# A change to a kernel

A Trainium2 kernel in Tile. Each change is traced through the code before it is run; then its result is given, and at the end why.

## The inputs

From the reference program:

~~~python
D_MODEL = 1024
BATCH = 1
SEQ = 1024
DEPTH = 2
DEC_BATCH = 8
DEC_SEQ = 4
PAST_LEN = 8192
PAGE_SIZE = 128
N_A_LAYERS = DEPTH // 2
N_B_LAYERS = DEPTH - N_A_LAYERS
GROUP_SIZE = 16
N_GROUPS = D_MODEL // GROUP_SIZE
STATE_N = 64
HEAD_DIM = 64
N_HEADS = D_MODEL // HEAD_DIM
N_KV_HEADS = 4
Q_PER_KV = N_HEADS // N_KV_HEADS
WINDOW = 128
D_FF = 4 * D_MODEL
EPS = 1e-6
DT_MIN = 1e-3
DT_MAX = 1e-1
F32 = jnp.float32
kernel_name = "yoco_s5_swa_sink_decoder_step"
_drawn_inputs = setup_inputs
def setup_inputs(seed: int = 0) -> dict:
    key = jax.random.key(seed)
    ks = jax.random.split(key, 32)
    def nrm(k, shape, scale):
        return jax.random.normal(k, shape, F32) * scale
    n_idx = jnp.arange(STATE_N, dtype=F32)
    a_shape = (N_A_LAYERS, N_GROUPS, STATE_N)
    return {
        "x_prompt": nrm(ks[0], (BATCH, SEQ, D_MODEL), 1.0),
        "x_sample": nrm(ks[1], (DEC_BATCH, DEC_SEQ, D_MODEL), 1.0),
        "state_ssm_re": nrm(ks[2], (N_A_LAYERS, DEC_BATCH, N_GROUPS, STATE_N), 0.5),
        "state_ssm_im": nrm(ks[3], (N_A_LAYERS, DEC_BATCH, N_GROUPS, STATE_N), 0.5),
        "cache_k": nrm(ks[4], (DEC_BATCH, WINDOW, N_KV_HEADS, HEAD_DIM), 1.0),
        "cache_v": nrm(ks[5], (DEC_BATCH, WINDOW, N_KV_HEADS, HEAD_DIM), 1.0),
        "norm_mix": 1.0 + nrm(ks[6], (DEPTH, D_MODEL), 0.02),
        "norm_ffn": 1.0 + nrm(ks[7], (DEPTH, D_MODEL), 0.02),
        "ssm_a_re": -0.5 + nrm(ks[8], a_shape, 0.01),
        "ssm_a_im": math.pi * n_idx + nrm(ks[9], a_shape, 0.01),
        "ssm_log_dt": jax.random.uniform(ks[10], (N_A_LAYERS, N_GROUPS), F32,
                                         minval=math.log(DT_MIN), maxval=math.log(DT_MAX)),
        "ssm_b_re": nrm(ks[11], (N_A_LAYERS, N_GROUPS, STATE_N, GROUP_SIZE), (2 * GROUP_SIZE) ** -0.5),
        "ssm_b_im": nrm(ks[12], (N_A_LAYERS, N_GROUPS, STATE_N, GROUP_SIZE), (2 * GROUP_SIZE) ** -0.5),
        "ssm_c_re": nrm(ks[13], (N_A_LAYERS, N_GROUPS, GROUP_SIZE, STATE_N), (2 * STATE_N) ** -0.5),
        "ssm_c_im": nrm(ks[14], (N_A_LAYERS, N_GROUPS, GROUP_SIZE, STATE_N), (2 * STATE_N) ** -0.5),
        "ssm_d": nrm(ks[15], (N_A_LAYERS, D_MODEL), 0.5),
        "ssm_w_glu": nrm(ks[16], (N_A_LAYERS, D_MODEL, 2 * D_MODEL), D_MODEL ** -0.5),
        "kv_norm": 1.0 + nrm(ks[17], (D_MODEL,), 0.02),
        "w_kv": nrm(ks[18], (D_MODEL, 2 * N_KV_HEADS * HEAD_DIM), D_MODEL ** -0.5),
        "k_norm": 1.0 + nrm(ks[19], (HEAD_DIM,), 0.02),
        "w_q": nrm(ks[20], (N_B_LAYERS, D_MODEL, N_HEADS * HEAD_DIM), D_MODEL ** -0.5),
        "q_norm": 1.0 + nrm(ks[21], (N_B_LAYERS, HEAD_DIM), 0.02),
        "attn_sinks": nrm(ks[22], (N_B_LAYERS, N_HEADS), 0.5),
        "w_o": nrm(ks[23], (N_B_LAYERS, N_HEADS * HEAD_DIM, D_MODEL), (N_HEADS * HEAD_DIM) ** -0.5),
        "w_up": nrm(ks[24], (DEPTH, D_MODEL, D_FF), D_MODEL ** -0.5),
        "w_down": nrm(ks[25], (DEPTH, D_FF, D_MODEL), D_FF ** -0.5),
    }
def setup_inputs(seed=0):
    import zlib
    import numpy as np
    out = dict(_drawn_inputs(seed))
    spreads = {}
    factors = {'ssm_a_re': 14.255, 'kv_norm': 2.865, 'k_norm': 2.827, 'q_norm': 8.0, 'attn_sinks': 8.0}
    for name, (base, spread) in spreads.items():
        noise = np.random.default_rng([zlib.crc32(name.encode()), seed]).standard_normal(out[name].shape)
        drawn = base * np.exp(spread * noise) if base else spread * noise
        out[name] = __import__('jax').numpy.asarray(drawn.astype(out[name].dtype))
    for name, factor in factors.items():
        out[name] = (out[name] * factor).astype(out[name].dtype)
    return out
~~~

## The kernel

This version passes the check below. Parts that the changes do not touch are left out, as marked.

~~~python
import math
from contextlib import ExitStack
import numpy as np
from concourse import mybir
import concourse.bass as bass
F=mybir.dt.float32; R=mybir.dt.float32r; I32=mybir.dt.int32
AF=mybir.ActivationFunctionType; OP=mybir.AluOpType
P=128; D=1024; NT=1056; NB=352; NH=528; KT=8; DFF=4096; EPS=1e-6
G=64; LC=8; NCH=128
SLOT=2176
TOK=[128*j for j in range(8)]+[NT-P]
NEG=-1e30
# ... lines 13 to 40 left out
class Core:
    def __init__(self, ctx, tc, I, consts):
# ... lines 43 to 47 left out
        self.x=[g.tile([P,NT],F,name=f"x{i}",tag=f"x{i}") for i in range(KT)]
# ... lines 49 to 52 left out
        self.ident=self.cst[:,0:128]
# ... lines 54 to 56 left out
        self.sink=self.sm(16); self.nsink=self.sm(16); self.sinkS=self.sm(4); self.nsinkS=self.sm(4)
        self.gqk=self.sm(2)
        self.gcol=g.tile([P,48],F,name="gcol")
        self.ex=g.tile([P,1216],F,name="ex"); self.ex2=g.tile([P,256],F,name="ex2")
        self.accs=g.tile([P,2*NT],F,name="accs"); self.acc=self.accs[:,0:NT]; self.sqx=self.accs[:,NT:2*NT]
# ... lines 62 to 68 left out
        self.ones=self.cs[:,0:1]; self.halfpi=self.cs[:,1:2]; self.mhalf=self.cs[:,2:18]
        self.ntq=0
        self.rtok=self.sm(9)
        self.wi=0; self.wfree=None
    def psum(self, **tags):
        self.pools.close()
        self.pp={t:self.pools.enter_context(self.tc.tile_pool(name="ps_"+t,bufs=n,space=bass.MemoryType.PSUM,reuse_waits="tile")) for t,n in tags.items()}
    auxtag="aux"
    def bank(self, tag=None):
        tag=tag or self.auxtag
        return self.pp[tag].tile([P,512],F,name="b_"+tag,tag="b_"+tag)
    def slot(self, i, dt=F, shape=(P,SLOT)):
# ... lines 81 to 83 left out
    def hl(self, i):
        return self.slot(i,R,(P,2,NT))
    def new_rt(self):
        self.rt=self.g.tile([P,2464],F,name="rt",tag="rt")
        self.rbc=self.rt[:,0:NT]; self.tqa=self.rt[:,NT:2464]
        self.tq=[self.tqa[:,i*NB:(i+1)*NB] for i in range(4)]
    def sm(self,n):
        a=self.small[:,self.nsm:self.nsm+n]; self.nsm+=n; assert self.nsm<=248; return a
    def load(self, i, ap, kt, m):
        t=self.wt(i,F,(P,kt,m))
        self.nc.sync.dma_start(t,ap)
        return t
    def split(self, i, raw, gam=None, eng=None):
        nc=self.nc; kt,m=raw.shape[1],raw.shape[2]
        hi=self.wt(3+i,R,(P,kt,m)); lo=self.wt(6+i,R,(P,kt,m))
        if gam is None:
            nc.scalar.copy(hi,raw)
            (eng or nc.vector).tensor_tensor(lo,raw,hi.bitcast(F),op=OP.subtract)
        else:
            for k in range(kt):
                nc.scalar.mul(hi[:,k,:],raw[:,k,:],gam[:,k:k+1])
            for k in range(kt):
                nc.vector.scalar_tensor_tensor(lo[:,k,:],raw[:,k,:],gam[:,k:k+1],hi[:,k,:].bitcast(F),op0=OP.mult,op1=OP.subtract)
        return hi,lo
    def prep(self, jobs):
        raws={}; ws={}; wid={}; lru=[0,1,2]
        at={}
        for i,j in enumerate(jobs):
            if j.get('w') is None: continue
            c=j.get('wid',lru[0]); lru.remove(c); lru.append(c); wid[i]=c
            at.setdefault(i-j.get('la',3),[]).append((0,i))
            at.setdefault(i-j.get('sa',2),[]).append((1,i))
        def loads(k):
            for o,i in at.get(k,[]):
                if o==0: raws[i]=self.load(wid[i],*jobs[i]['w'])
        def splits(k):
            for o,i in at.get(k,[]):
                if o==1: ws[i]=self.split(wid[i],raws.pop(i),jobs[i].get('gam'),jobs[i].get('eng'))
        return jobs,ws,loads,splits
    def run(self, st):
        jobs,ws,loads,splits=st
        prev=None
        for i,j in enumerate(jobs):
# ... lines 127 to 131 left out
            prev=j['mm'](ws.pop(i,None))
        if prev is not None: prev()
    def acc_tile(self):
        return [self.bank("acc") for _ in range(3)]
    late=()
    def mm_tile(self, ps, hi, lo, c0, X, start=True, stop=True, mid=None, kts=None, K=None):
        nc=self.nc; K=K or len(X)
        for k in (kts if kts is not None else range(K)):
            if self.late and k: self.late.pop(0)()
            if len(self.late)>4: self.late.pop(0)()
            if mid is not None: mid(k)
            x=X[k]
            for part,w in ((0,hi),(1,hi),(0,lo)):
                wk=w[:,k,c0:c0+P]
                for nb in range(3):
                    nc.tensor.matmul(ps[nb][:,:NB],wk,x[:,part,nb*NB:(nb+1)*NB],
                        start=start and k==0 and part==0 and w is hi, stop=stop and k==K-1 and w is lo)
    def mm_last(self, ps, hi, lo, c0, X):
        for nb in range(3):
            for k,x in enumerate(X):
                if self.late and k: self.late.pop(0)()
                for part,w in ((0,hi),(1,hi),(0,lo)):
                    self.nc.tensor.matmul(ps[nb][:,:NB],w[:,k,c0:c0+P],x[:,part,nb*NB:(nb+1)*NB],start=k==0 and part==0 and w is hi,stop=k==len(X)-1 and w is lo)
# ... lines 155 to 169 left out
    def xsq(self, x, first, tmp=None):
        nc=self.nc; tmp=self.sqx if tmp is None else tmp
        if first: nc.scalar.square(self.acc,x)
        else:
            nc.scalar.square(tmp,x)
            nc.vector.tensor_tensor(self.acc,self.acc,tmp,op=OP.add)
    def rms_tok(self):
        nc=self.nc
        ps=self.bank()
        for j in range(9):
            nc.tensor.matmul(ps[:,j:j+1],self.acc[:,TOK[j]:TOK[j]+P],self.ones,start=True,stop=True)
        return self.rstd(ps)
    def rstd(self, ps):
        nc=self.nc; r=self.rtok
        nc.vector.tensor_scalar(r,ps[:,:9],1.0/D,EPS,op0=OP.mult,op1=OP.add)
        nc.gpsimd.tensor_tensor(r,r,self.mhalf[:,:9],op=OP.pow)
        return r
    def bcast_tok(self, r, dst):
        nc=self.nc
        for j0,n in ((0,4),(4,4),(8,1)):
            ps=self.bank()
            for j in range(j0,j0+n):
                nc.tensor.transpose(ps[:,(j-j0)*P:(j-j0+1)*P],r[:,j:j+1].to_broadcast([P,P]),self.ident)
            if n>1: nc.scalar.copy(dst[:,j0*P:(j0+n)*P],ps)
            else: nc.scalar.copy(dst[:,1024:1056],ps[:,96:128])
    def s_ops(self, gam, xd, B):
        nc=self.nc; V=nc.vector; A=nc.scalar; mult,add,sub=OP.mult,OP.add,OP.subtract
        op=[{} for _ in range(4)]; Z=lambda:None
        lo=lambda m: self.x[m][:,0:NH]; up=lambda m: self.x[m][:,NH:NT]
        sc={}
        def two(i):
            t=self.slot(i,R); return [t[:,1088*u:1088*u+NT].rearrange("p (a n) -> p a n",a=2) for u in range(2)]
        def xt(m): return self.g.tile([P,2,NH],R,name=f"xo{m}",tag=f"x{m}")
        def hi(j,n,dst,src,g=None):
            op[j][n]=dst
            if g is None: A.copy(dst[:,0],src)
            else: A.mul(dst[:,0],src,g)
            def low():
                if g is None: V.tensor_tensor(dst[:,1],src,dst[:,0].bitcast(F),op=sub)
                else: V.scalar_tensor_tensor(dst[:,1],src,g,dst[:,0].bitcast(F),op0=mult,op1=sub)
            return low
        ga=lambda j: gam[:,2*j:2*j+1]; gb=lambda j: gam[:,2*j+1:2*j+2]
        stt=V.scalar_tensor_tensor
        def diff(j): V.tensor_tensor(sc[j][0],up(2*j),lo(2*j),op=sub)
        def gx(j): A.mul(sc[j][1],up(2*j+1),gb(j))
        def s2(j): stt(sc[j][2],sc[j][0],ga(j),sc[j][1],op0=mult,op1=sub)
        def s4(j): stt(sc[j][0],lo(2*j+1),gb(j),sc[j][2],op0=mult,op1=add)
        def s3(j): stt(sc[j][2],up(2*j),ga(j),sc[j][1],op0=mult,op1=sub)
        def own(j):
            l=[hi(j,'3',xt(2*j+1),sc[j][1]),hi(j,'4',xt(2*j),sc[j][0])]
            for f in l: f()
        def full(j,t12,b,t3):
            diff(j); l5=hi(j,'5',t12[1],sc[j][0],ga(j)); gx(j); l1=hi(j,'1',b[0],lo(2*j),ga(j))
            s2(j); l5(); l6=hi(j,'6',t12[0],sc[j][2]); l2=hi(j,'2',b[1],lo(2*j+1),gb(j))
            l1(); s4(j); l6(); l2(); s3(j); l7=hi(j,'7',t3,sc[j][2]); own(j); l7()
        def ready(m):
            self.xsq(self.x[m],m==0)
            nc.sync.dma_start(xd[m],self.x[m])
            if m==1:
                Z.e=self.g.tile([P,592],F,name="exb",tag="exb")[:,0:NH]
                for j in range(4): sc[j]=[self.ex[:,0:NH],self.ex[:,NH:2*NH],Z.e]
                Z.h=two(12); full(0,two(10),two(B[0]),Z.h[0])
            if m==3: full(1,two(11),two(B[1]),Z.h[1])
        def free(k):
            if k==0:
                t=two(8); diff(2); l5=hi(2,'5',t[1],sc[2][0],ga(2)); gx(2); s2(2); l5(); l6=hi(2,'6',t[0],Z.e); s4(2); l6(); s3(2)
            if k==1:
                t=two(B[2]); l=[hi(2,'1',t[0],lo(4),ga(2)),hi(2,'2',t[1],lo(5),gb(2))]
                for f in l: f()
                own(2)
            if k==2: Z.b=two(B[3]); hi(3,'1',Z.b[0],lo(6),ga(3))()
            if k==3: Z.h=two(1); hi(2,'7',Z.h[0],Z.e)()
            if k==4: Z.t=two(3); diff(3); hi(3,'5',Z.t[1],sc[3][0],ga(3))()
        def late(n):
            if n==0: l2=hi(3,'2',Z.b[1],lo(7),gb(3)); gx(3); s2(3); l6=hi(3,'6',Z.t[0],Z.e); l2(); s4(3); l6()
            if n==1: s3(3); own(3); hi(3,'7',Z.h[1],Z.e)()
        def part(m,a,b,p):
            if (m,'b') not in sc:
                if m//2 not in sc: sc[m//2]=two(B[m//2])
                sc[m,'b']=op[m//2]['12'[m%2]]=sc[m//2][m%2]
            self.xpart(self.x[m][:,a:b],sc[m,'b'][:,:,a:b],gam[:,m:m+1],p)
        def begin(E):
# ... lines 252 to 272 stand in the diff
        op,ready,free,late=sops[:4]
        hd=self.dp.tile([32,P,NT],F,name="hd")
        wv=w_up.rearrange("(j a k) m -> a k j m",a=2,k=P)
        raw={}; sets={}; S={}
        def load(p):
            ts=[self.wt(0,F,(P,4,256)),self.wt(2,F,(P,4,256))] if p%2==0 else [self.wt(1,F,(P,4,256)),Z.E[0].rearrange("p (j m) -> p j m",j=4)]
            for a in range(2): nc.sync.dma_start(ts[a],wv[a][:,:,256*p:256*p+256])
            raw[p]=ts
        ORD0='1256473'; ORD='1265743'
        def prep(p,n):
            r1,r2=raw[p]; i=(ORD if p else ORD0).index(n)
            w=self.wt(TAG[i],R,(P,2,4,P)) if i!=2 else Z.w6
            a11,a21,a12,a22=r1[:,:,0:P],r1[:,:,P:256],r2[:,:,0:P],r2[:,:,P:256]
            if n in '56' and (p,1) not in S:
                S[p,1]=Z.s[0]; V.tensor_tensor(Z.s[0],a21,a22,op=OP.add)
            if n=='1': src=a11
            if n=='2': src=a12
            if n=='4': src=a22
            if n=='5': src=Z.s[0]
            if n=='6': src=Z.s[1]; V.tensor_tensor(src,a11,Z.s[0],op=OP.subtract)
            if n=='7': src=Z.s[2]; V.tensor_tensor(src,a21,a11,op=OP.subtract)
            if n=='3': src=Z.s[3]; V.tensor_tensor(src,a12,Z.s[1],op=OP.add)
            A.copy(w[:,0],src)
            V.tensor_tensor(w[:,1],src,w[:,0].bitcast(F),op=OP.subtract)
            sets[p,n]=w
        def prod(p,n,js,bank,start,stop,mid=None):
            w=sets[p,n]
            for j in js:
                if mid: mid(j)
                o=op[j][n]
                for part,q in ((0,0),(1,0),(0,1)):
                    for h in range(2):
                        T.matmul(bank[:,h,0:264],w[:,q,j,:],o[:,part,264*h:264*h+264],start=start and j==js[0] and part==0 and q==0,stop=stop and j==js[-1] and q==1,skip_group_check=True)
        v2=lambda ap: ap.rearrange("p (h n) -> p h n",h=2)
        ns=[0,0]
        def tot(a,bank):
            s=self.tqa[:,NH*(ns[0]%2):NH*(ns[0]%2)+NH]; ns[0]+=1
            V.tensor_tensor(v2(s),v2(a),bank[:,:,0:264],op=OP.add); return s
        def emit(s,p,i,h):
            V.scalar_tensor_tensor(s,s,0.0,self.rbc[:,NH*h:NH*h+NH],op0=OP.max,op1=OP.mult)
            q=Z.st[ns[1]%4]; ns[1]+=1
            A.square(q,s); nc.sync.dma_start(hd[2*p+i][:,NH*h:NH*h+NH],q)
        c1,u2,u3=self.sqx[:,0:NH],self.sqx[:,NH:NT],self.ex[:,0:NH]
        def room(k):
            if k==5: t=self.slot(R3[0]); Z.E=[t[:,0:1024],t[:,1088:2112]]; Z.f=[t]
            if k==6: Z.w6=self.slot(R3[1],R)[:,0:1024].rearrange("p (a j m) -> p a j m",a=2,j=4)
            if k==7:
                t=self.slot(R3[2]); Z.E+=[t[:,0:1024]]; Z.f+=[t]
                if att: sops[4].begin(Z.f)
                Z.st=[t[:,1088+NH*i:1088+NH*i+NH] for i in range(2)]+[self.ex[:,NH:2*NH],sops[4].e]
            if k in (5,7): Z.s=[e[:,512*i:512*i+512].rearrange("p (j m) -> p j m",j=4) for e in Z.E[1:3] for i in range(2)]
            if k==6 and not att: prep(0,'5')
        def pair(p):
            b={}
            def q(n): b[n]=self.pp["q"].tile([P,2,512],F,name="b_q",tag="b_q"); return b[n]
            def slot(n):
# ... lines 329 to 342 stand in the diff
                    if n=='5': prod(p,'5',range(4),q('5'),True,True,(lambda j: self.rms_tok() if j==0 else None) if p==0 and not att else None)
                    if n=='4a': prod(p,'4',(0,1),q('4'),True,True)
                    if n=='4b':
                        prod(p,'4',(2,3),b['4'],False,True)
                        def f():
                            emit(b['s'],p,0,0); emit(b['s2'],p,1,1); emit(tot(u3,b['4']),p,1,0)
                        return f
                    if n=='4':
                        prod(p,'4',range(4),q('4'),True,True)
                        return lambda: emit(tot(u3,b['4']),p,1,0)
                    if n=='6':
                        prod(p,'6',range(4),b['A'],False,True)
                        return lambda: A.copy(v2(u2),b['A'][:,:,0:264])
                    if n=='7':
                        prod(p,'7',range(4),b['A'],False,True,(lambda j: self.bcast_tok(self.rtok,self.rbc) if j==2 else None) if p==0 else None)
                        def f():
                            A.copy(v2(u3),b['A'][:,:,0:264])
                            b['s2']=tot(u3,b['5'])
                            if p: emit(b['s2'],p,1,1)
                        return f
                    if n=='3':
                        prod(p,'3',range(4),b['5'],False,True)
# ... lines 365 to 373 stand in the diff
                    lambda: prep(0,'7'),lambda: prep(0,'3'),lambda: prep(1,'1'),lambda: prep(1,'2')]
                return [dict(mm=slot(n),**({'mid':f} if f else {})) for n,f in zip(('1','2a','5','2b','6','4a','7','4b','3'),mids)]
            def mid(i):
                def f():
                    if i==1 and p<15: load(p+1)
                    if i==2 and p==15: hload(0)
                    if i>4 and p==15: hsplit(0,2*i-10); hsplit(0,2*i-9)
                    if i<5: prep(p,ORD[i+2])
                    elif p<15: prep(p+1,ORD[i-5])
                return f
            return [dict(mm=slot(n),mid=mid(i)) for i,n in enumerate(ORD)]
        hs={}
        def hload(e):
            hs[e]=[self.hl(i) for i in (OD if e%2 else EV)]
            for k in range(4): nc.sync.dma_start(hs[e][k][:,1,:].bitcast(F),hd[4*e+k])
        def xload(m):
            self.x[m]=self.g.tile([P,NT],F,name=f"x{m}",tag=f"x{m}"); nc.sync.dma_start(self.x[m],xd[m])
        def hsplit(e,k):
            t=hs[e][k]; r=t[:,1,:].bitcast(F)
            A.copy(t[:,0,:],r); V.tensor_tensor(t[:,1,:],r,t[:,0,:].bitcast(F),op=OP.subtract)
        def down(e,mp):
            def mm(w):
                pss=[self.acc_tile(),self.acc_tile()]
                if e==0 and mp==0: pss.reverse()
                def ev(j):
                    m=2*mp+j
                    for nb in range(3):
                        xn=self.nb(self.x[m],nb)
                        V.tensor_tensor(xn,xn,pss[j][nb][:,:NB],op=OP.add)
# ... lines 403 to 407 left out
            def mid():
                if e==0 and mp==0:
                    self.psum(aux=2,acc=6)
# ... lines 411 to 417 left out
        for e in range(8):
            for mp in range(4): jobs.append(down(e,mp))
        return jobs,dict(load=lambda: load(0),prep=lambda: (prep(0,'1'),prep(0,'2')),free=lambda k: (free(k),room(k)),room=room)
    def ssm(self, out_p, out_s, early):
        nc=self.nc; I=self.I; V=nc.vector; A=nc.scalar; PL=nc.gpsimd; T=nc.tensor
        self.psum(aux=8)
        S=self.Ss=[self.slot(i) for i in range(13)]; W=[self.wt(i) for i in range(9)]; X=self.x; ident=self.ident
        mult,add,sub=OP.mult,OP.add,OP.subtract
# ... lines 426 to 449 left out
        ex=self.ex
        ap9=pc(ex,0,576).rearrange("p (c g t) -> p c g t",c=2,g=32)
        Shi=pc(ex,576,512).rearrange("p (c b g) -> p c b g",c=2,b=8)
        Hf=pc(ex,1088,64).rearrange("p (c g) -> p c g",c=2)
        rho8=pc(ex,1152,32); rp=pc(ex,1184,8); Dg=pc(ex,1192,8); ssq=pc(ex,1200,9)
# ... lines 455 to 477 left out
        for i,a in enumerate([I['norm_mix'][0:1,:],I['ssm_d'],I['norm_ffn'][0:1,:],I['kv_norm'].unsqueeze(0),I['norm_mix'][1:2,:],I['norm_ffn'][1:2,:]]):
# ... lines 479 to 495 left out
        def samples():
            A.activation(X[0][32:64,0:1024],xs,AF.Square,accum_out=ssq[32:64,8:9])
            V.tensor_scalar(ssq[32:64,8:9],ssq[32:64,8:9],1.0/D,EPS,op0=mult,op1=add)
# ... lines 499 to 504 left out
        pb=self.bank()
        T.transpose(pb[:,64:96],ldb,ident[:32,:32])
        T.transpose(pb[:,0:32],W0[0:32,0:128],ident[:32,:32])
        T.transpose(pb[:,32:64],W0[0:32,128:256],ident[:32,:32])
        pr=W[3]
        are=pc(pr,0,32); aim=pc(pr,32,32); ldt=pc(pr,64,32); dt=pc(pr,96,32)
        V.tensor_copy(pr[:,0:96],pb[:,0:96])
        psB=[self.bank() for _ in range(2)]
        for c in range(2):
            for e in range(16):
                T.transpose(psB[c][:,e*32:(e+1)*32],nat[c][:,e::16],ident[:32,:32])
# ... lines 516 to 518 left out
        def vexp(dst,src,n,t):
# ... lines 520 to 522 left out
            return [lambda: ts(r,src,88.0,-87.0,op0=OP.min,op1=OP.max),
                lambda: ts(k,r,1.4426950408889634,MAG,op0=mult,op1=add),
                lambda: ts(k,k,MAG,None,op0=sub),
                lambda: stt(r,k,-0.693359375,r,op0=mult,op1=add),
                lambda: stt(r,k,2.12194440e-4,r,op0=mult,op1=add),
                lambda: ts(k,k,127.0,None,op0=add),
                lambda: ts(q,r,cf[0],None,op0=mult),
                lambda: V.tensor_copy(ki,k)]+[lambda c=c: stt(q,q,c,r,op0=add,op1=mult) for c in cf[1:2]]+[
                lambda: ts(ki,ki,23,None,op0=OP.logical_shift_left)]+[lambda c=c: stt(q,q,c,r,op0=add,op1=mult) for c in cf[2:]]+[
                lambda: stt(dst,q,1.0,kf,op0=add,op1=mult)]
# ... lines 533 to 540 left out
        A1=[lambda: ts(th[:,1,:],th[:,0,:],8.0,None,op0=mult),
# ... lines 542 to 544 left out
            lambda: ts(kk,thf,1.0/(2*math.pi),MAG,op0=mult,op1=add),
            lambda: ts(kk,kk,MAG,None,op0=sub)]
        A1+=[lambda c=c,src=src: stt(rr,kk,-c,src,op0=mult,op1=add) for c,src in ((c1,thf),(c2,rr),(c3,rr))]
        A1+=[lambda: ts(rr,rr,3.1415925,-3.1415925,op0=OP.min,op1=OP.max),
# ... lines 549 to 551 left out
            lambda: V.tensor_tensor(w1,w1,w2,op=add),
            lambda: V.reciprocal(w1,w1)]
        A2=[lambda: ts(xx[:,32:64],xx[:,0:32],8.0,None,op0=mult)]+vexp(mg,xx,64,X[5])
        while A1 or A2:
            for l in (A1,A2):
                if l: l.pop(0)()
        sn=pc(W[6],0,256).rearrange("p (j g) -> p j g",j=8); cn=pc(W[6],256,256).rearrange("p (j g) -> p j g",j=8)
        A.activation(pc(W[6],0,256),rr,AF.Sin)
        A.activation(pc(W[6],256,256),ra,AF.Sin,scale=-1.0,bias=self.halfpi)
        samples()
        for r in range(8):
            A.activation(X[0][:,0:1024],x_t[r//2][:,r%2,:],AF.Square,accum_out=ssq[:,r:r+1])
        V.tensor_copy(rho8,mg[:,32:64])
        def cmul(eng,o,a,b,t):
# ... lines 566 to 570 left out
            eng.tensor_tensor(o[1],o[1],t[1],op=add)
# ... lines 572 to 583 left out
        pt=[pt0,pt1]
        for lo,j in ((2,2),(4,3),(8,4)): grow(PL,B16,lo,lo,sd(j),pt)
        grow(PL,A8,2,2,sd(6),pt)
        f=pc(pr,512,64).rearrange("p (c g) -> p c g",c=2)
        V.tensor_scalar(nr,ab[0],-1.0,None,op0=add)
        V.tensor_tensor(w3,ab[1],aim,op=mult)
        V.tensor_tensor(w2,nr,are,op=mult)
        V.tensor_tensor(w4,ab[1],are,op=mult)
        V.tensor_tensor(nr,nr,aim,op=mult)
        V.tensor_tensor(w2,w2,w3,op=add)
        V.tensor_tensor(w4,w4,nr,op=sub)
# ... lines 595 to 601 left out
        V.tensor_scalar(rp,ssq[:,0:8],1.0/D,EPS,op0=mult,op1=add)
# ... lines 603 to 605 left out
        grow(PL,A8,4,4,sd(7),pt)
# ... lines 607 to 609 left out
        psC=[self.bank() for _ in range(2)]
        for c in range(2):
            for e in range(16):
                T.transpose(psC[c][:,e*32:(e+1)*32],nat[2+c][:,e*128:e*128+128],ident[:32,:32])
            A.activation(Cq[:,c].rearrange("p g e -> p e g"),psC[c].rearrange("p (e g) -> p e g",e=16),AF.Copy,scale=1.0-2.0*c)
        pb=self.bank()
        T.transpose(pb[:,0:48],gr,ident[:48,:48])
        A.copy(self.gcol,pb[:,0:48])
        PL.memset(H_[:,:,:,8:9],0.0)
        def prelude2():
# ... lines 620 to 629 left out
            for c in range(2):
                for h in range(2):
                    T.transpose(pb[:,(2*c+h)*128:(2*c+h+1)*128],hn[:,c,h,:],ident)
# ... lines 633 to 643 left out
        def s1_p(ft,eng=PL,t=None):
            gs=gsl(ft); t=[a[:,0:448].rearrange("p (g t e) -> p g t e",g=4,t=7) for a in t or pt]
# ... lines 646 to 648 left out
        def s1_p0():
            gs=gsl(0); b=[self.bank() for _ in range(2)]
# ... lines 651 to 659 left out
            tt(p0,p0,t[0],op=sub); tt(p1,p1,t[1],op=add)
        def s1_e(ft,eng=PL,t=None):
            gs=gsl(ft); t=[a[:,0:448].rearrange("p (g t e) -> p g t e",g=4,t=7) for a in t or pt]
            E=E_[ft%2]
# ... lines 664 to 666 left out
        def s1_q(ft):
# ... lines 668 to 678 left out
            V.tensor_tensor(q0,q0,t0,op=add)
# ... lines 680 to 684 left out
        def s1_U(ft):
            U=U_[ft%2]
            for h in range(2):
                pb=self.bank()
                for i in range(4):
                    g=4*h+i
                    T.transpose(pb[:,i*128:i*128+128],uf[:,g,:,:],ident)
                A.copy(U[:,4*h:4*h+4,8:136],v3(pb,4))
            pb=self.bank(); p0=32*(ft%4)
            for g in range(8):
                T.transpose(pb[:,g*16:g*16+16],xsb[ft//4][p0:p0+16,g,:],ident[p0:p0+16,p0:p0+16])
# ... lines 696 to 702 left out
        def s1_K2(ft):
            pb=kb.pop(ft); k=Kd[ft%2]
            V.scalar_tensor_tensor(k[:,112:128],self.mask16,Dg[:,ft:ft+1],pb[:,0:16],op0=mult,op1=add)
# ... lines 706 to 710 left out
        def s1_PT(ft):
            PT=PT_[ft%2]
            for h in range(2):
                pb=self.bank()
                pv=pb.rearrange("p (a g c n) -> p a g c n",a=2,g=2,c=2)
                for a in range(2):
                    for c in range(2):
                        T.transpose(pv[:,a,:,c,:],P_[:,c,2*h+a,:,:],ident)
# ... lines 719 to 732 left out
        def s2_rot(ft,part):
            E=E_[ft%2]; Er,Ei=E[:,0],E[:,1]; tt=V.tensor_tensor
            t0,t1=[t[:,0:512].rearrange("p (g k) -> p g k",g=4) for t in (dt0,dt1)]
            s=sp[ft]; Sr,Si=[s[:,c].rearrange("p (g k) -> p g k",g=4) for c in range(2)]
            if part:
                for c in range(2):
                    for gp in range(4):
                        z=s[:,c,128*gp:128*gp+128]
                        V.tensor_tensor_scan(z,rho8[:,4*ft+gp:4*ft+gp+1].to_broadcast([P,128]),z,0.0,mult,add)
# ... lines 742 to 791 left out
        self.psum(aux=3,s=2,c=1)
# ... lines 793 to 809 left out
        self.psum(aux=5,acc=3); self.new_rt()
# ... lines 811 to 840 left out
    def glu(self, w, final, tail, rest, states, last):
        nc=self.nc; I=self.I
        def first(wt):
            ps=self.g0=self.acc_tile(); done=[0]
# ... lines 845 to 864 left out
        def job(i):
            m=i//2; gate=i%2==0
            def mm(wt):
                if i==15: pg=self.acc_tile()
                ps=self.g0 if i==0 else self.acc_tile() if i!=14 else None
# ... lines 870 to 903 left out
    def kvq(self, X, qs, vs, out):
# ... lines 905 to 911 left out
        def norm(dst,g,sq):
# ... lines 913 to 925 left out
            def bc(i):
                j0,n=((0,4),(4,4),(8,1))[i]
                pb=self.bank()
                for j in range(j0,j0+n):
                    T.transpose(pb[:,(j-j0)*P:(j-j0+1)*P],self.scb[:,j,:],self.ident)
# ... lines 931 to 933 left out
            return [lambda: A.square(sq(),dst()),ms,spread]+[lambda i=i: bc(i) for i in range(3)]
        nrm=[]
        sc={}
        def norm_row(dst,g):
            if not sc:
                t=self.slot(qs[3],R)
                sc['hi']=t[:,0:NT]; sc['lo']=t[:,NT:2*NT]; sc['b']=self.g.tile([P,592],R,name="exb",tag="exb")[:,0:P]
                A.copy(sc['b'].rearrange("p (h n) -> p h n",h=2),self.bones.unsqueeze(2).to_broadcast([P,2,64]))
            e=self.ex
            rs=[e[:,64:416],e[:,768:1120]]; us=[e[:,416:768],self.tq[3],self.tq[2]]
            def lo(i):
                V.tensor_tensor(self.nb(sc['lo'],i),self.tq[i],self.nb(sc['hi'],i).bitcast(F),op=OP.subtract)
            def sq():
                for i in range(3):
                    d=self.nb(dst(),i)
                    A.square(self.nb(sc['hi'],i),d); PL.tensor_tensor(self.tq[i],d,d,op=OP.mult)
                for i in range(3): lo(i)
            pbs=[None]*3
            def a(i):
                pb=pbs[i]=self.bank()[:,:NB]; r=rs[i%2]; u=us[i]
                T.matmul(pb,sc['b'],self.nb(sc['hi'],i),start=True,stop=False)
                T.matmul(pb,sc['b'],self.nb(sc['lo'],i),start=False,stop=True)
                A.activation(r,pb,AF.Ln,scale=1.0/64,bias=self.epsc)
                A.activation(r,r,AF.Exp,scale=-0.5)
                A.square(u,r)
            def b(i):
                r=rs[i%2]; u=us[i]
                V.scalar_tensor_tensor(u,pbs[i],64*EPS,u,op0=OP.add,op1=OP.mult)
# ... lines 962 to 969 left out
            return [sq,both((a,0),),both((a,1),(b,0)),both((b,1),(a,2)),both((b,2),(c,0)),both((c,1),(c,2))]
        self.pend=pend
        k0=[]
        def tile(dst,g,w,gam,kt=None,old=False,last=False):
            def mm(wt):
                ps=self.acc_tile()
                def mid(k):
                    if kt==1:
                        if k==1: self.rms_tok()
                        if k==4: self.bcast_tok(self.rtok,self.rbc)
                    if k>3 and nrm: nrm.pop(0)()
                    if last and self.early and k: self.early.pop(0)()
                self.mm_tile(ps,wt[0],wt[1],0,X,mid=mid)
                def evac_n():
                    rest=nrm[:] if kt is None else []
                    if rest: nrm.clear()
                    for nb in range(3): V.tensor_tensor(self.nb(dst(),nb),ps[nb][:,:NB],self.nb(self.rbc,nb),op=OP.mult)
                    for f in rest: f()
                    nrm.extend(norm_row(dst,g))
                    if kt!=1: nrm.pop(0)()
                def evac():
                    while nrm: nrm.pop(0)()
                    for nb in range(3): A.copy(self.nb(dst(),nb),ps[nb][:,:NB])
                    pend.extend(norm(dst,g,(lambda: self.sq7) if last else (lambda: self.tqa[:,0:NT])))
                if kt==0: A.preload_act_table_set('natural_log_exp_and_others'); k0.append(evac_n); return None
                if kt==1: k0.pop()()
# ... lines 996 to 998 left out
        def vjob(h):
            def mm(wt):
                vps.append(wt)
# ... lines 1002 to 1004 left out
                def ev(j):
                    o=ob[j//2][:,(j%2)*256:(j%2)*256+256]
                    A.mul(self.v[:,j,:] if j<8 else self.vw,o,self.rtok[:,j:j+1])
                for j in range(9):
                    if j%2==0: ob.append(self.bank("acc"))
                    o=ob[-1][:,(j%2)*256:(j%2)*256+256]
                    for k in range(8):
                        x=X[k]; hi,lo=vps[k//4]
                        xh=x[:,0,TOK[j]:TOK[j]+P]; xl=x[:,1,TOK[j]:TOK[j]+P]
                        T.matmul(o,xh,hi[:,k%4,:],start=k==0,stop=False)
                        T.matmul(o,xh,lo[:,k%4,:],start=False,stop=False)
                        T.matmul(o,xl,hi[:,k%4,:],start=False,stop=k==7)
                    if j and nrm: nrm.pop(0)()
# ... lines 1018 to 1025 left out
        def q(m):
            if self.q[m] is None:
                t=self.slot(qs[m//2])
                self.q[m]=t[:,0:NT]; self.q[m+1]=t[:,NT:2*NT]
            return self.q[m]
# ... lines 1031 to 1036 left out
    def attn(self, X, out, final, Y):
        nc=self.nc; I=self.I; V=nc.vector; A=nc.scalar; T=nc.tensor; PL=nc.gpsimd
        mult,add,sub=OP.mult,OP.add,OP.subtract
        ident=self.ident; dma=nc.sync.dma_start
        Z=lambda:None
        CH=((0,2),(2,4),(4,6),(6,8))
        def setup():
            f32=lambda ap: ap.bitcast(F)
            Z.ex=self.g.tile([P,592],F,name="exb",tag="exb"); Z.nd=Z.ex[:,0:256]
# ... lines 1046 to 1048 left out
            self.sq7=t[:,64:64+NT]
# ... lines 1050 to 1053 left out
        def setup2():
# ... lines 1055 to 1061 left out
            Z.PTn=t[96:128,0:256]; Z.xt=t[:,512:512+288]
            Z.Kc=self.ex[:,0:1024].rearrange("p (b n) -> p b n",b=8)
            Z.ns=self.ex[:,1024:1216]
            Z.Ss=Z.ex[:,256:578].rearrange("p (f n) -> p f n",f=2)
            Z.oh=None
        st=[[self.sm(4) for _ in range(4)] for _ in range(2)]
        sst=self.sm(8)
# ... lines 1069 to 1080 left out
        live={}
        def scores(s,tag="sc"):
            v,b=divmod(s,8); k0=0 if b else 128; S=Z.S[s%2]; mx,nm,den,rd=st[s%2]
            V.tensor_copy(S[:,:,256],self.sink[:,4*v:4*v+4])
            bs=[self.bank(tag) for _ in range(2)]
# ... lines 1086 to 1090 left out
            for h in range(4):
                V.tensor_tensor_reduce(S[:,h,k0:256],bs[h//2][:,(h%2)*256+k0:(h%2)*256+256],Z.bias[:,h,k0:256],1.0,-3e38,OP.add,OP.max,mx[:,h:h+1])
            V.scalar_tensor_tensor(nm,mx,-1.0,self.nsink[:,4*v:4*v+4],op0=mult,op1=OP.min)
            live[s]=(S,k0,den,rd,nm)
        def soft(s):
            S,k0,den,rd,nm=live[s]
            for h in range(4):
                A.activation(S[:,h,k0:257],S[:,h,k0:257],AF.Exp,bias=nm[:,h:h+1],accum_out=den[:,h:h+1])
# ... lines 1099 to 1103 left out
        def trans(s):
            S,k0,*_=live.pop(s)
            for kb in range(k0//128,2):
                pb=self.bank("pt")
                for h in range(4):
                    T.transpose(pb[:,128*h:128*h+128],S[:,h,128*kb:128*kb+128],ident)
                live[s,kb]=pb
        def copy_p(s):
            if s%8: A.copy(Z.PT[:,s%2,0,:],live.pop((s,0)))
            V.tensor_copy(Z.PT[:,s%2,1,:],live.pop((s,1)))
        def pv(s):
            v,b=divmod(s,8)
# ... lines 1116 to 1121 left out
        def split_o(s):
            v,b=divmod(s,8)
            if Z.oh is None: Z.oh=self.g.tile([P,2,2,2,288],R,name="oh",tag="rt")
            n0=128*(b%2); o=Z.oh[:,(b//2)%2]; pb=live.pop((s,'o'))[:,0:256].rearrange("p (k n) -> p k n",k=2)
# ... lines 1126 to 1131 left out
        def oproj(v,c,m):
            n=256 if c<3 else 288
            pb=self.bank("acc"); o=Z.oh[:,c%2,:,:,:n]
            hi,lo=wts[v,m//4]; c0=(m%4)*P
            for k in range(2):
                for part,wt in ((0,hi),(1,hi),(0,lo)):
                    T.matmul(pb[:,:n],wt[:,k,c0:c0+P],o[:,part,k,:],start=k==0 and part==0 and wt is hi,stop=k==1 and wt is lo)
            return pb
        def xadd(c,m,pb,two):
            n=256 if c<3 else 288
            xn=self.x[m][:,256*c:256*c+n]
            if two:
                A.copy(Z.xt[:,:n],pb[:,:n])
                PL.tensor_tensor(xn,xn,Z.xt[:,:n],op=add)
            else: V.tensor_tensor(xn,xn,pb[:,:n],op=add)
# ... lines 1147 to 1149 left out
        def s_k(v,h):
            r=krow(v)
            if True:
                pb=self.bank("pt")
                for i in range(4): T.transpose(pb[0:64,128*i:128*i+128],Z.Kn[:,4*h+i,:],ident)
# ... lines 1155 to 1161 left out
        def s_score(v):
            r=krow(v); pb=self.bank("acc"); pv_=pb[:,0:320].rearrange("p (f n) -> p f n",f=2); S=Z.Ss
# ... lines 1164 to 1169 left out
            V.scalar_tensor_tensor(S[:,:,0:128],Z.ns[:,0:128].unsqueeze(1).to_broadcast([P,2,128]),sl,pv_[:,:,0:128],op0=mult,op1=add)
            V.scalar_tensor_tensor(S[:,:,128:160],Z.ns[:,128:192].rearrange("p (f n) -> p f n",f=2),sl,pv_[:,:,128:160],op0=mult,op1=add)
# ... lines 1172 to 1175 left out
        def s_soft(v):
            nm,den,rd=live['s']; S=Z.Ss
            for f in range(2):
                A.activation(S[:,f,:],S[:,f,:],AF.Exp,bias=nm[:,f:f+1],accum_out=den[:,f:f+1])
# ... lines 1180 to 1184 left out
        def s_trans(v):
            S=Z.Ss; pb=self.bank("acc")
            for f in range(2):
                T.transpose(pb[:,128*f:128*f+128],S[:,f,0:128],ident)
                T.transpose(pb[0:32,256+128*f:384+128*f],S[:,f,128:160],ident)
            A.copy(Z.PTs,pb[:,0:256])
            A.copy(Z.PTn,pb[0:32,256:512])
        def s_pv(v):
            pb=self.bank("acc")
# ... lines 1194 to 1200 left out
        def outk():
            pb=self.bank("acc"); o=Z.ok
            for t in range(2):
                T.transpose(pb[:,128*t:128*t+128],self.kf[t][:,896:1024],ident)
                T.transpose(pb[0:32,256+128*t:384+128*t],self.kf[t][:,1024:1056],ident)
# ... lines 1206 to 1209 left out
        def early(i):
# ... lines 1211 to 1213 left out
            if i==4: scores(0,"acc"); soft(0)
            if i in (3,5): self.pend.pop(0)()
# ... lines 1216 to 1222 left out
        todo=[]
        pend=[]
        raws={}
        def w_load(v):
            for h in range(2):
                raws[h]=self.load(h,I['w_o'][0][256*v:256*v+256,512*h:512*h+512].rearrange("(k p) m -> p k m",p=P),2,512)
        def outs(n,last=False):
            for i in range(min(n,len(todo))):
                v,c,m=todo.pop(0)
                pend.append((c,m,oproj(v,c,m),m%4==1 and not last))
        def adds():
            while pend: xadd(*pend.pop(0))
        def chunk(s):
            v,b=divmod(s,8)
            split_o(s)
            if b%2: todo.extend((v,b//2,m) for m in range(8))
        def step(s):
            v,b=divmod(s,8)
# ... lines 1241 to 1270 left out
            if s>1 and self.pend: self.pend.pop(0)()
# ... lines 1272 to 1274 left out
                dma(out[c][:,0:124].rearrange("b p h d -> b (p h d)"),I[nm][:,4:128].rearrange("b p h d -> b (p h d)"))
            if i in (0,1): s_k(v,i)
            if i==2: s_score(v)
            if i==4: s_soft(v)
            if i==5: s_trans(v)
            if b==4 and v<3: w_load(v+1)
            if s==31: adds()
        def ajob(i):
            def mm(w):
                if i==0:
                    self.psum(sc=2,pt=2,pv=1,acc=3); self.auxtag="acc"
                    start()
                for s in range(4*i,4*i+4): step(s)
                return None
            return dict(mm=mm)
        def tail(w):
            n=len(todo)-8
            for i in range(n): outs(1,True); adds()
            for m in range(4): final(4+m,256,512,1)
            for k in (5,6,7): Y.f['room'](k)
# ... lines 1295 to 1301 stand in the diff
            return None
        return [ajob(i) for i in range(8)]+[dict(mm=tail)]
    def y_out(self, slots, y_p, y_s):
        nc=self.nc; self.late=[]; n=[0]; bufs=[]
        yp=y_p[0].rearrange("(b p) d -> p b d",p=P); ys=y_s.rearrange("b q d -> q b d")
        def part(m,i):
            c=slice(m*P,m*P+P)
            def go():
                if not bufs: bufs.extend(self.slot(k) for k in slots)
                pb=self.bank(); o=bufs[n[0]%len(bufs)]; n[0]+=1
                if i<2:
                    for j in range(4):
                        nc.tensor.transpose(pb[:,j*P:j*P+P],self.x[m][:,(4*i+j)*P:(4*i+j+1)*P],self.ident)
                    nc.scalar.copy(o[:,0:512],pb)
                    nc.sync.dma_start(yp[:,4*i:4*i+4,c],o[:,0:512].rearrange("p (b n) -> p b n",b=4))
                else:
                    nc.tensor.transpose(pb[0:32,0:P],self.x[m][:,1024:1056],self.ident)
                    nc.scalar.copy(o[0:32,0:P],pb[0:32,0:P])
                    for q in range(4): nc.sync.dma_start(ys[3-q][:,c],o[8*q:8*q+8,0:P])
            return go
        def final(m):
            self.late.extend(part(m,i) for i in range(3))
        return final
def yoco_kernel(tc, I, C, out):
    with ExitStack() as ctx:
# ... lines 1327 to 1329 left out
        xd=c.dp.tile([8,P,NT],F,name="xd")
# ... lines 1331 to 1338 left out
        xd1=c.dp.tile([8,P,NT],F,name="xd1")
        so1=c.s_ops(g[:,40:48],xd1,OD)
        up,so1[4].f=c.mlp_s(I['w_up'][1],I['w_down'][1],so1,xd1,c.y_out((8,10,11,12),out['y_p'],out['y_s']),OD,B,(5,8,None,3,6,4,7),(2,0,1),(0,2,6),True)
        jobs+=c.attn(XS,out,so1[4].part,so1[4])
        st.append(c.prep(jobs+up))
        def early():
            _,ws,loads,splits=st[0]
            f=[]
            def first(n):
                if not f: f.append(c.glu_first(lambda: ws[0]))
                f[0](n)
            return first,loads,splits
        st.append(c.ssm([out['re_p'],out['im_p']],[out['re_s'],out['im_s']],early))
        c.run(st[0])
        while c.late: c.late.pop(0)()
# ... lines 1354 to 1357 left out
def kernel(**inputs):
# ... lines 1359 to 1362 left out
    arrays,I,C,out={},{},{},{}
# ... lines 1364 to 1366 left out
        I[name]=nc.dram_tensor(f"in_{name}_dram",a.shape,mybir.dt.from_np(a.dtype),kind="ExternalInput").ap()
# ... lines 1368 to 1375 left out
    return tuple(r.results[0][f"out_{name}_dram"] for name,_ in _OUTS)
~~~

## The check

Each version is built for the chip and then run in the instruction-level simulator with its race detector on. The run must end, and the outputs must be finite and agree with the reference within bounds. A version can fail by a data race, a semaphore race, a deadlock, NaN or inf, wrong values, a read of memory that it has not written, or a refusal by the build. The simulator fills memory that was never written with NaN and refuses most reads of bytes that still belong to an earlier tile. Tile gives a tile its slot at its first write; tiles of one tag take their slots in the order in which the code first writes them, while other ready work may be reordered; a deadlock over slots is found when the kernel is built. The race detector takes semaphore waits and drains, with what follows from them, as order. Queue order serves between TensorE's matmuls and transposes, except in the row-tile case below; on another engine it does not order a compute instruction's write after an earlier compute instruction's read, whatever the distance. It also counts as data races, when nothing orders them, two engines on one PSUM bank and 32-partition quadrant, reads included; two matmuls from different row tiles of one tiling mode into one bank and quadrant; and two Pool instructions in which different Q7 cores both read or both write the same 16 partitions, the cores being counted from each operand's start partition. A wait on an engine's compute instruction covers its earlier compute instructions. Most reads of SBUF or PSUM bytes last written under another tensor's name are refused, padding included.

## Change 1, to the kernel above

~~~diff
--- before.py
+++ after.py
@@ -252,21 +252,32 @@
             Z.e=self.g.tile([P,592],F,name="exb",tag="exb")[:,0:NH]
             Z.t=[two(i) for i in (7,9,10,11)]; Z.h=two(12)+two(8)
             w=self.wt(1); a,b=E
-            for j,l in enumerate(((self.sqx[:,0:NH],self.sqx[:,NH:NT],w[:,0:NH]),(self.ex[:,0:NH],self.ex[:,NH:2*NH],Z.e),
+            for j,l in enumerate(((self.acc[:,0:NH],self.acc[:,NH:NT],w[:,0:NH]),(self.ex[:,0:NH],self.ex[:,NH:2*NH],Z.e),
                 (a[:,0:NH],a[:,NH:NT],b[:,0:NH]),(b[:,NH:NT],b[:,1088:1088+NH],b[:,1088+NH:1088+NT]))): sc[j]=list(l)
-            Z.ps=self.bank("sc")
+            Z.todo=[]; Z.l={}; Z.sq=self.sm(18)
         def ready2(m):
             self.nc.sync.dma_start(xd[m],self.x[m])
-            A.square(self.acc,self.x[m])
-            for p in range(2): part(m,512,NH,p)
+            part(m,512,NH,0)
+            j=m//2
+            if m%2: gx(j); diff(j); l5=hi(j,'5',Z.t[j][1],sc[j][0],ga(j))
+            part(m,512,NH,1)
+            for _ in range(2-m%2): Z.todo and Z.todo.pop(0)()
             if m%2:
-                j=m//2; diff(j); l5=hi(j,'5',Z.t[j][1],sc[j][0],ga(j)); gx(j); s2(j); l5(); l6=hi(j,'6',Z.t[j][0],sc[j][2]); s4(j); l6()
-        def sums(m):
-            for j in range(9):
-                nc.tensor.matmul(Z.ps[:,j:j+1],self.acc[:,TOK[j]:TOK[j]+P],self.ones,start=m==0 and j==0,stop=m==7,skip_group_check=True)
-            if m==7: self.rstd(Z.ps)
-        def late2(j): s3(j); l7=hi(j,'7',Z.h[j],sc[j][2]); own(j); l7()
-        Z.part=part; Z.begin=begin; Z.ready=ready2; Z.sums=sums; Z.late=late2
+                l=[]
+                def a(): s2(j); l.append(hi(j,'6',Z.t[j][0],sc[j][2]))
+                Z.todo+=[a,l5,lambda: l[0]()]
+        def square(i):
+            f,j=divmod(i,9)
+            pb=self.bank(("pt","sc")[i%2] if f==0 else "aux")
+            for k in range(4): nc.tensor.transpose(pb[:,P*k:P*k+P],self.x[4*f+k][:,TOK[j]:TOK[j]+P],self.ident)
+            A.activation(pb,pb,AF.Square,accum_out=Z.sq[:,i:i+1])
+            if i==17:
+                V.tensor_tensor(self.rtok,Z.sq[:,0:9],Z.sq[:,9:18],op=add); self.rstd(self.rtok)
+        def late2(n):
+            if n<4: s4(n); s3(n); Z.l[n]=[hi(n,'4',Z.o(2*n),sc[n][0]),hi(n,'7',Z.h[n],sc[n][2]),hi(n,'3',Z.o(2*n+1),sc[n][1])]
+            else:
+                for j in range(4): Z.l[j][n-4]()
+        Z.o=xt; Z.part=part; Z.begin=begin; Z.ready=ready2; Z.square=square; Z.late=late2
         return op,ready,free,late,Z
     def mlp_s(self, w_up, w_down, sops, xd, final, EV, OD, TAG, WID, R3, att=False):
         nc=self.nc; V=nc.vector; A=nc.scalar; T=nc.tensor; jobs=[]; Z=lambda:None
@@ -329,14 +340,16 @@
                 def mm(_):
                     if n=='1':
                         b['A']=self.pp["A"].tile([P,2,512],F,name="b_A",tag="b_A")
-                        prod(p,'1',range(4),b['A'],True,True)
+                        def m1(j):
+                            if j: sops[4].square(7+2*j); sops[4].square(8+2*j)
+                        prod(p,'1',range(4),b['A'],True,True,m1 if p==0 and att else None)
                         return lambda: A.copy(v2(c1),b['A'][:,:,0:264])
                     if n=='2':
                         prod(p,'2',range(4),q('2'),True,True)
                         return lambda: emit(tot(c1,b['2']),p,0,0)
                     if n=='2a': prod(p,'2',range(3),q('2'),True,True)
                     if n=='2b':
-                        if att: prod(p,'2',range(4),q('2'),True,True)
+                        if att: prod(p,'2',range(4),q('2'),True,True,lambda j: sops[4].square(15+j) if j<3 else None)
                         else: prod(p,'2',(3,),b['2'],False,True)
                         def f(): b['s']=tot(c1,b['2'])
                         return f
@@ -365,9 +378,14 @@
                         return lambda: emit(tot(u2,b['5']),p,0,1)
                 return mm
             if p==0 and att:
-                l2=sops[4].late
-                mids=[lambda: (self.psum(aux=2,q=2,A=1),prep(0,'5'),l2(0)),lambda: prep(0,'6'),lambda: l2(1),lambda: (l2(2),load(1),l2(3),prep(0,'4')),
-                    lambda: prep(0,'7'),lambda: prep(0,'3'),lambda: prep(1,'1'),lambda: prep(1,'2')]
+                Y=sops[4]; l2=Y.late
+                def m0():
+                    self.psum(aux=2,q=2,A=1)
+                    while Y.todo: Y.todo.pop(0)()
+                    prep(0,'5')
+                mids=[m0,lambda: (prep(0,'6'),l2(0),l2(1)),lambda: (l2(2),l2(3),l2(4),prep(0,'4')),lambda: (l2(5),prep(0,'7')),
+                    lambda: (l2(6),load(1),prep(0,'3')),None,lambda: prep(1,'1'),lambda: prep(1,'2')]
+                mids[5]=lambda: None
                 return [dict(mm=slot(n),mid=f) for n,f in zip(('1','2b','5','6','4a','7','4b','3'),mids)]
             if p==0:
                 mids=[lambda: (self.psum(aux=2,q=2,A=1),late(0),load(1)),lambda: prep(0,'6'),None,lambda: prep(0,'4'),lambda: late(1),
@@ -1295,7 +1313,8 @@
             Y.f['load']()
             for m in range(9):
                 if m<8: outs(1,True); adds()
-                if m: Y.sums(m-1)
+                if m==4:
+                    for i in range(9): Y.square(i)
                 if m<8: Y.ready(m)
                 if m==6: Y.f['prep']()
             self.auxtag="aux"; self.new_rt()
~~~

### Trace

**Step 1. The hunks.**
- `begin`: moves `sc[0][0]` and `sc[0][1]` from the halves of `sqx` to the halves of `acc`. It drops the bank `Z.ps` and adds `Z.todo`, `Z.l` and 18 columns `Z.sq` of `small`.
- `ready2`: drops the square into `acc`, splits the two `part` calls, and defers `s2`, the '5' low and '6' into `Z.todo`.
- `sums` is replaced by `square(i)`: four transposes into one bank, an in-place Square with `accum_out`, then `rtok` at i=17.
- `late2(n)`: n<4 makes s4, s3 and the high parts; n=4..6 makes the lows.
- Slots '1' and '2b' of pair 0 get squares in `mid`.
- The `mids` list is rearranged; `load(1)` moves to `mids[4]`.
- `tail`: `sums` goes, and squares 0..8 run at m==4.

**Step 2. Is every square index issued once, after its x is final?**
In `tail`, `if m==4: for i in range(9): Y.square(i)` gives i=0..8, f=0, reading x[0..3]. Trips m=0..3 have already run `outs(1,True); adds()` for those tiles. In slot '1', `if j: square(7+2*j); square(8+2*j)` gives 9,10; 11,12; 13,14. In '2b', `square(15+j) if j<3` gives 15, 16, 17. These read x[4..7], final after trip m=7. All 18 columns are written before `Z.sq[:,0:9]+Z.sq[:,9:18]` at i=17. '2b' with `att` exists only in pair 0, so nothing repeats.

**Step 3. Arithmetic of the sum.**
The transpose puts token TOK[j]+p on partition p and 128 features in columns 128k. With k=0..3 the bank holds 512 features, and `accum_out` sums them into column i=9f+j. The add gives all 1024 features per token, and `rstd(self.rtok)` slices `ps[:,:9]` of a 9-column operand and scales by 1/D in place. j=8 starts at 928, so tokens 1024..1055 sit on partitions 96..127, which is what `ps[:,96:128]` in `bcast_tok` takes. The values agree with the former column sums.

**Step 4. Operand legality and banks.**
The transposes are fp32 128×128 into fp32 PSUM, filling 512 columns: one 2 KiB bank. The Square reads and writes that bank on ScalarE in fp32; the Trainium skill's PSUM page allows ScalarE writes of 4-byte dtypes. `accum_out` goes to SBUF [P,1]. TensorE and ScalarE touch the bank in turn, with Tile's dependency between them.

Tags: in `tail` the open pools are sc=2, pt=2, pv=1, acc=3, so "pt" and "sc" exist. For f=1 the tag is "aux", opened by `m0` (aux=2, q=2 of two banks, A=1 of two: 2+4+2=8). `mids[0]` must precede slot '1', since that slot takes `self.pp["A"]`. The open accumulation in A or q is in other banks, so the transposes clear none of its bits.

**Step 5. Do squares 9..17 read x tiles already replaced?**
`Z.o=xt` makes a new tile on tag x{m}, first written by `hi(n,'4',Z.o(2*n),...)` and `hi(n,'3',Z.o(2*n+1),...)`. `mids[1]` runs l2(0) and l2(1), replacing x0..x3. Squares 15..17 come afterwards but read x[4..7]. `mids[2]` runs l2(2) and l2(3), replacing x4..x7, and it belongs to '5', after '2b'. Lines 127 to 131 of `run` are left out; the psum switch in `mids[0]` shows that a job's mid precedes its mm. Within l2(n), `s4(n); s3(n)` read lo(2n+1) and up(2n) before the new tiles are written. The lows in n=4..6 have no gamma and read only `sc` and `dst`, so no old x is touched later.

**Step 6. Order within each sc entry.**
m odd: gx writes sc1, diff writes sc0, and hi '5' reads sc0. Deferred: `a` (s2 writes sc2 and the high of '6'), l5 (reads sc0), then the low of '6' (reads sc2). Pops: m=2 takes two and m=3 takes one before appending three more; the same holds at 4,5 and 6,7. After m=7, three remain, drained by `while Y.todo` in `m0`. s4, which overwrites sc0, and s3, which overwrites sc2, come only in `mids[1]` and `mids[2]`. `j` and `l` are locals of each `ready2` call, so the closures keep their own pair.

**Step 7. Are the sc buffers overwritten before the lows at l2(4), l2(5), l2(6)?**
- sc[0]: acc halves and wt(1). `c1` and `u2` are written in `sqx` by the evacuations of '1' and '6', so the move to `acc` keeps them apart. The removed square was the tail's writer of `acc`, and `rms_tok` in '5' runs only when not `att`. wt(1) is retaken by `load(1)` in `mids[4]`; sc[0][2] is last read by l2(5) in `mids[3]`.
- sc[1]: ex and Z.e. `u3` is ex[:,0:528], written after '7'; its reader l2(4) is in `mids[2]`. `Z.st` uses ex[:,528:1056] and Z.e from the first emit, after '4b'; l2(6) is earlier.
- sc[2]: a[0:528], a[528:1056], b[0:528]. `load(1)` writes a[0:1024] after l2(6) within `mids[4]`. `Z.s[2]`=b[0:512] is written by prep(0,'7') after l2(5) in `mids[3]`. `Z.s[3]`=b[512:1024] is written by prep(0,'3') in `mids[4]`.
- sc[3][0]=b[528:1056] is read by l2(4) before `Z.s[3]`. sc[3][1] and sc[3][2] lie under the first two `Z.st`, used only from '4b'.
- `Z.s[0]` and `Z.s[1]`=a[1088:2112] overlap no sc.
Each overwrite follows its last reader in code order, and Tile turns that into waits.

**Step 8. Are operands complete before their products?**
'5' and '6' lows: drained in `m0`. '4' low: l2(4) in `mids[2]`, before '4a'. '7' low: l2(5) in `mids[3]`; the mids zip as '1','2b','5','6','4a','7', so that is before '6'. '3' low: l2(6) in `mids[4]`. Weights: '5' in m0, '6' in `mids[1]`, '4' in `mids[2]`, '7' in `mids[3]`, '3' in `mids[4]`, each ahead of its slot. prep(1,'1') and prep(1,'2') in `mids[6]` and `mids[7]` follow `load(1)`. The list has eight entries, and the None at index 5 is replaced.

**Step 9. rtok and its reader.**
`rtok` is finished in '2b'; `bcast_tok` runs in '7' at j==2 into `rbc` from `new_rt()`, and the first emit is after '4b'. No read comes early.

**Step 10. Space and slot cycles.**
`Z.sq=self.sm(18)` must keep nsm ≤ 248; visible calls make 51+32+8, plus 18 = 109. Other calls are in left-out lines. `begin` is called once, from room(7). Two aux banks rotate through transpose and Square pairs, each bank's only reader issued directly after it, so no wait points forward.

**Step 11. Weighing.**
No certain fault emerged. The riskiest new access is squares 15..17 reading x[4..7] close to the tiles that replace them; `lambda: (l2(2),l2(3),l2(4),prep(0,'4'))`, placed at slot '5', closes it. Left open are the unseen `sm` total and the unseen `xpart`. The forecast is a pass.

Verdict before the run: it passes the check (chance of passing: 84 in 100).

### Result

The version passed the check. It also gave the right result on a Trainium2 chip.

## Why change 1 passed

A near version deadlocked:

~~~text
DeadlockException: Deadlock detected!
Tile W1_15343 (needed by I-15344, InstDMACopy from kernel.py::290) is waiting for a slot of tag 'W1' (without tag= or offset=, a tile's tag is its name) of pool 'g' (bufs=1); all of that tag's slots are held by W1_14935.
Tile xo4_15229 (needed by I-15230, InstTensorCopy from kernel.py::205) is waiting for a slot of tag 'x4' of pool 'g' (bufs=1); all of that tag's slots are held by x4_7375.
Tile b_aux_15273 (needed by I-15274, InstMatmult from kernel.py::272) is waiting for a slot of tag 'b_aux' (without tag= or offset=, a tile's tag is its name) of pool 'ps_aux' (bufs=2); all of that tag's slots are held by b_aux_15249, b_aux_15261.
[cut]
~~~

From that version to this one:

~~~diff
--- before.py
+++ after.py
@@ -341,5 +341,7 @@
                     if n=='1':
                         b['A']=self.pp["A"].tile([P,2,512],F,name="b_A",tag="b_A")
-                        prod(p,'1',range(4),b['A'],True,True)
+                        def m1(j):
+                            if j: sops[4].square(7+2*j); sops[4].square(8+2*j)
+                        prod(p,'1',range(4),b['A'],True,True,m1 if p==0 and att else None)
                         return lambda: A.copy(v2(c1),b['A'][:,:,0:264])
                     if n=='2':
@@ -348,9 +350,9 @@
                     if n=='2a': prod(p,'2',range(3),q('2'),True,True)
                     if n=='2b':
-                        if att: prod(p,'2',range(4),q('2'),True,True,lambda j: sops[4].square(9+j))
+                        if att: prod(p,'2',range(4),q('2'),True,True,lambda j: sops[4].square(15+j) if j<3 else None)
                         else: prod(p,'2',(3,),b['2'],False,True)
                         def f(): b['s']=tot(c1,b['2'])
                         return f
-                    if n=='5': prod(p,'5',range(4),q('5'),True,True,(lambda j: sops[4].square(13+j) if att else self.rms_tok() if j==0 else None) if p==0 else None)
+                    if n=='5': prod(p,'5',range(4),q('5'),True,True,(lambda j: self.rms_tok() if j==0 else None) if p==0 and not att else None)
                     if n=='4a': prod(p,'4',(0,1),q('4'),True,True)
                     if n=='4b':
@@ -363,5 +365,5 @@
                         return lambda: emit(tot(u3,b['4']),p,1,0)
                     if n=='6':
-                        prod(p,'6',range(4),b['A'],False,True,(lambda j: sops[4].square(17) if j==0 else None) if p==0 and att else None)
+                        prod(p,'6',range(4),b['A'],False,True)
                         return lambda: A.copy(v2(u2),b['A'][:,:,0:264])
                     if n=='7':
~~~

The place most easily broken is where `late2` puts new tiles on the tags of x[4..7]. `lambda: (l2(2),l2(3),l2(4),prep(0,'4'))` is slot '5's mid; through `Z.o=xt` it first writes `xo4`. That write needs the old x4 released, and it is safe if every `square` of x[4..7] stands earlier in the code. It does: `square(7+2*j); square(8+2*j)` in '1' covers 9 to 14, and `square(15+j) if j<3` in '2b' covers 15 to 17.

The near version kept squares 13 to 16 in '5' and 17 in '6', behind that mid. Its message fits: `xo4_15229` waits for x4, held by `x4_7375`; the later `b_aux_15273` waits for banks held by `b_aux_15249` and `b_aux_15261`. The copy needs readers that come after it. Likely those two banks' Squares are queued on ScalarE behind the copy, so neither bank is freed. `W1_15343` is likely downstream: its `load(1)` follows l2(5), the last reader of wt(1).

The deciding rule is the message's: with bufs=1 a tile waits until the tag's holder is released, and here the holder's release depends on instructions behind the waiting one. The near version never became a program, so no chip question arises; this version also ran right on the chip.

The trace in hindsight. The forecast was right. Step 5 decided it: it placed squares 15 to 17 before `mids[2]` replaces x4..x7, and step 11 named that access as the riskiest. Recounted: 9 squares at m==4, 6 in '1' and 3 in '2b' make 18; the printed `sm` calls make 109. Step 5 inferred from the psum switch that a job's mid precedes its mm, since that part of `run` is left out; the near message agrees, as `xo4_15229` has a lower number than `b_aux_15249`. The result settles the open `sm` total, and the unseen `xpart` caused no failure.

To carry over. When reads of a tile are moved into later jobs of a software pipeline, check that each stands in the code before the first write of the tile that takes over its single-buffer tag.
